# A change to a kernel

A Trainium2 kernel in raw Bass. Each change is traced through the code before it is run; then its result is given, and at the end why.

## The inputs

From the reference program:

~~~python
D_MODEL = 1024
BATCH = 1
SEQ = 128
DEPTH = 4
DEC_BATCH = 1
DEC_SEQ = 256
PAST_LEN = 128
GRID_W = 64
N_MIXERS = 3
N_GMLP_LAYERS = (DEPTH + 2) // 3
N_SSD_LAYERS = (DEPTH + 1) // 3
N_HGRN_LAYERS = DEPTH // 3
ALPHA = (2.0 * DEPTH) ** 0.25
BETA = (8.0 * DEPTH) ** -0.25
LN_EPS = 1e-5
GMLP_CHUNK = 128
GMLP_WIDTH = 2 * D_MODEL
GMLP_GROUPS = 8
GMLP_GROUP_DIM = GMLP_WIDTH // GMLP_GROUPS
SSD_INNER = 2 * D_MODEL
SSD_HEADDIM = 64
SSD_HEADS = SSD_INNER // SSD_HEADDIM
SSD_GROUPS = 4
SSD_STATE = 128
SSD_CONV = 3
SSD_CHUNK = 128
SSD_CONV_DIM = SSD_INNER + 2 * SSD_GROUPS * SSD_STATE
SSD_IN_DIM = SSD_INNER + SSD_CONV_DIM + 2 * SSD_HEADS
HGRN_HEADS = 8
HGRN_KDIM = 128
HGRN_VDIM = D_MODEL // HGRN_HEADS
HGRN_KW = HGRN_HEADS * HGRN_KDIM
HGRN_VW = HGRN_HEADS * HGRN_VDIM
HGRN_CHUNK = 64
HGRN_IN_DIM = 3 * HGRN_KW + 2 * HGRN_VW
N_EXPERTS = 16
N_EXPERT_GROUPS = 4
EXPERTS_PER_GROUP = N_EXPERTS // N_EXPERT_GROUPS
TOP_K = 2
D_EXPERT = 256
~~~

The reference program's inputs, by name, type and shape:

~~~text
x_prompt: float32 [1, 128, 1024]
x_sample: float32 [1, 256, 1024]
state_ssd: float32 [1, 1, 2, 32, 64, 128]
state_hgrn: float32 [1, 1, 2, 8, 128, 128]
c: float32 [1, 1024]
c_ctx: float32 [1024]
w_mod: float32 [4, 1024, 6144]
b_mod: float32 [4, 6144]
ln_g: float32 [4, 2, 1024]
ln_b: float32 [4, 2, 1024]
gmlp_w_in: float32 [2, 1024, 4096]
gmlp_ln_g: float32 [2, 2048]
gmlp_ln_b: float32 [2, 2048]
gmlp_w_s: float32 [2, 8, 128, 128]
gmlp_b_s: float32 [2, 8, 128]
gmlp_w_out: float32 [2, 2048, 1024]
ssd_w_in: float32 [1, 1024, 5184]
ssd_conv_w: float32 [1, 3, 3072]
ssd_conv_b: float32 [1, 3072]
ssd_dt_bias: float32 [1, 2, 32]
ssd_a_log: float32 [1, 2, 32]
ssd_d_skip: float32 [1, 32]
ssd_norm_g: float32 [1, 2048]
ssd_w_out: float32 [1, 2048, 1024]
hgrn_w_in: float32 [1, 1024, 5120]
hgrn_lb_logits: float32 [4, 2, 1024]
hgrn_norm_g: float32 [1, 128]
hgrn_w_out: float32 [1, 1024, 1024]
moe_w_router: float32 [1024, 16]
moe_b_router: float32 [16]
moe_w_gu: float32 [4, 16, 1024, 512]
moe_w_down: float32 [4, 16, 256, 1024]
~~~

## The kernel

This version passes the check below. Parts that the changes do not touch are left out, as marked.

~~~python
import math
from contextlib import ExitStack
import concourse.bass as bass
import numpy as np
from concourse import mybir
F32 = mybir.dt.float32
F32R = mybir.dt.float32r
U32 = mybir.dt.uint32
I32 = mybir.dt.int32
BF16 = mybir.dt.bfloat16
ALU = mybir.AluOpType
ACT = mybir.ActivationFunctionType
AX = mybir.AxisListType
P = 128
# ... lines 15 to 18 left out
NT = T // P
# ... lines 20 to 27 left out
SI = SH * SP_
SSD_IN = 2 * SI + 2 * SG_ * SN + 2 * SH
HH = 8
LEVELS = 7
# ... lines 32 to 35 left out
SPL = 4
# ... lines 37 to 96 left out
    slots, fills, before, held, count, narrow, i = [], [], [], {}, [0] * RING, 0, 0
# ... lines 98 to 117 left out
    def link(self, ins):
        self.n += 1
        ins.then_inc(self.sem, 1)
        self.eng.wait_ge(self.sem, self.n)
def trunk(nc, A, O):
    places, chunk_rows, (slot_of, fill_of, held_before) = stream_plan()
    NCHUNK = len(chunk_rows)
    NSUB = 2 * NCHUNK
    order_of = [s for s in range(NSUB) if chunk_rows[s // 2] > 0]
    nth = [0]
# ... lines 128 to 135 left out
    with ctx:
# ... lines 137 to 161 left out
        ident = fixed("ident", [P, P])
# ... lines 163 to 169 left out
        def ar(name, shape, dt=F32, kb=0.0):
            return at(name, shape, dt, AR + int(kb * KB))
        def yr(name, shape, dt=F32, kb=0.0):
            assert kb * KB + 4 * int(np.prod(shape[1:])) <= 12 * KB, name
            return at(name, shape, dt, yoff + int(kb * KB))
# ... lines 175 to 217 left out
        sg = yr("sg", [P, 2, DE], F32, 0)
        hid = yr("hid", [P, 2, DE], F32, 2)
        hidt = yr("hidt", [P, 2, 2, P], F32, 4)
        srow = yr("srow", [P, T], F32, 6)
        dslot = yr("dslot", [P, NT, P], F32, 7.5)
# ... lines 223 to 226 left out
        xt = ar("xt", [P, NT, SI], F32, 36)
        bt = ar("bt", [P, NT, 4 * SN], F32, 60)
        cb = ar("cb", [P, NT, P], F32, 66)
# ... lines 230 to 248 stand in the diff
        sgy = ar("sgy", [P, 2, T], F32, 81)
        ssq = ar("ssq", [P, 2, T], F32, 84)
        srr = ar("srr", [P, T], F32, 87)
        sout = ar("sout", [P, 2, T], F32, 0)
        s0 = yr("s0", [P, 2, 512], F32, 0)
        s1 = yr("s1", [P, 2, 512], F32, 4)
        xdd = yr("xdd", [P, 2, 512], F32, 8)
# ... lines 256 to 259 left out
        hf_flat = ar("hf", [P, 2 * span + P], F32, 36)
        hk, hf = [a[:, 0:2 * span].rearrange("p (d h t) -> p d h t", d=2, h=HH) for a in (hk_flat, hf_flat)]
# ... lines 262 to 264 left out
        lvl = ar("lvl", [P, LEVELS, P], U32, 72)
        uws = [ar("uw0", [P, 2, T], F32, 76), ar("uw1", [P, 2, T], F32, 79), ar("uw2", [P, 2, T], F32, 85.75)]
        att = yr("att", [P, T], F32, 10)
        hs0 = yr("hs0", [P, 2, HH, P], F32, 0)
        hqe = yr("hqe", [P, 2, LS], F32, 8)
# ... lines 270 to 279 left out
        ps = ctx.enter_context(nc.psum_tensor("ps", [P, 8, 512], F32))
        def bank(b):
            return ps[:, b, 0:T]
# ... lines 283 to 297 left out
        S = {n: sem(n) for n in names}
# ... lines 299 to 302 left out
        def _(sp):
            def load(c, src):
                p = held_before[c]
                if p is None:
                    if slot_of[c] >= RAW:
                        sp.wait_ge(S["sub_done"], nth[2 * c])
                elif chunk_rows[p] > 0:
                    sp.wait_ge(S["sub_done"], nth[2 * p] + 2)
# ... lines 311 to 335 left out
            for j in range(START_MODS):
                load_mod(0, j // 2 + MOD_GROUP * (j % 2))
                if j == 3:
                    sp.dma_start(x[:, :, :], A["x_t"]).then_inc(S["x_in"], 16)
                    sp.dma_start(h32[:, :, 0:LS], A["pos_t"]).then_inc(S["x_in"], 16)
                    sp.dma_start(ident[:, :], A["masks"][:, 0:P]).then_inc(S["x_in"], 16)
                    sp.dma_start(le0[:, :], A["masks"][:, P:2 * P]).then_inc(S["const_in"], 16)
                    sp.dma_start(wrt[:, :, :], A["w_router"].rearrange("(k p) e -> p k e", p=P)).then_inc(S["router_in"], 16)
            for l in range(DEPTH):
# ... lines 345 to 396 left out
                first = {}
# ... lines 398 to 414 left out
        def sb(name, j=0):
            part = places[name]
            return 2 * part[j // 2] + j % 2 if j < 2 * len(part) else 2 * part[-1] + 2 + j - 2 * len(part)
# ... lines 418 to 427 left out
        def act_ssd(act, l, feed):
            for j in range(24):
                s = sb((l, "xs"), j)
                if j == 0:
                    feed(sb((l, "dt")) + 3)
                    act.wait_ge(S["dt_vec"], 1)
                    act.activation(dtw[:, 2, :], dtw[:, 1, :], ACT.Exp).then_inc(S["dt_act"], 1)
                    act.activation(ea[:, :], c_("alog", 0, 64), ACT.Exp).then_inc(S["dt_act"], 1)
                    act.wait_ge(S["dt_vec"], 2)
                    act.activation(dtw[:, 4, :], dtw[:, 3, :], ACT.Ln).then_inc(S["dt_act"], 1)
                    act.wait_ge(S["dt_vec"], 4)
# ... lines 439 to 443 left out
                if j == 3:
                    act.wait_ge(S["acs_done"], 3)
                    act.activation(acst[:, :, :].rearrange("p t n -> p (t n)"), bank(6), ACT.Copy).then_inc(S["dt_act"], 1)
                act.wait_ge(S["sub_done"], nth[s] + 1)
# ... lines 448 to 450 left out
                act.activation(stg[:, j % 2, LC + 3:T + 3], ps[:, j % 4, LC:T], ACT.Copy).then_inc(S["stage_ready"], 1)
# ... lines 452 to 457 left out
            for n in range(15):
                act.wait_ge(S["xpose_done"], n + 1)
                t, g = divmod(n, 5)
                dst = xt[:, t, g * 512:(g + 1) * 512] if g < 4 else bt[:, t, :]
                act.activation(dst, ps[:, 4 + n % 4, :], ACT.Copy).then_inc(S["xpose_read"], 1)
            for g in range(SG_):
                act.wait_ge(S["cb_done"], g + 1)
                act.activation(cb[:, :, :].rearrange("p t n -> p (t n)"), bank(6 + g % 2), ACT.Copy).then_inc(S["cb_read"], 1)
                for d in range(2):
                    act.wait_ge(S["st_done"], 4 * g + d + 1)
                    act.activation(sce[0][:, d, :, :].rearrange("p a b -> p (a b)"), ps[:, 4 + d, :], ACT.Copy).then_inc(S["stout_read"], 1)
                    act.wait_ge(S["stout_read"], 2 * g + d + 1)
                    act.dma_start(O["n_ssd"][d][:, g * 512:(g + 1) * 512],
                                  sce[0][:, d, :, :].rearrange("p a b -> p (a b)")).then_inc(S["st_out"], 16)
                for u in range(6 * g, 6 * g + 6):
                    t = (u % 6) // 2
                    if t:
# ... lines 475 to 479 left out
                        else:
                            act.wait_ge(S["ydone"], u - 1)
                        act.activation(sce[u % 2][:, :, :, :].rearrange("p d r n -> p d (r n)"),
# ... lines 483 to 489 stand in the diff
                        feed(sb((l, "z"), z_of(u - 1)) + 3)
                    if z_act_of(u) is not None:
                        f = z_act_of(u)
                        act.wait_ge(S["sub_done"], nth[sb((l, "z"), f + 1)] + 1)
                        act.activation(ps[:, 4:6, 0:T], ps[:, 4:6, 0:T], ACT.Silu).then_inc(S["z_act"], 2)
            for j in range(17):
                if j % 2 == 0 and j < 8:
                    feed(sb((l, "z"), SCAN_Z + j // 2) + 3)
                if j % 2 == 0 and 2 <= j < 10:
                    f = SCAN_Z + j // 2 - 1
                    act.wait_ge(S["sub_done"], nth[sb((l, "z"), f)] + 1)
                    if f >= SCAN_Z + 2:
                        act.wait_ge(S["gz_ready"], f - 1)
                    act.activation(szt[:, f % 2, :], bank(f % 4), ACT.Silu).then_inc(S["z_act"], 1)
                if j:
# ... lines 505 to 509 left out
                    act.activation(syh[:, j - 1, :], sgy[:, (j - 1) % 2, :], ACT.Copy).then_inc(S["syh_ready"], 1)
            feed(sb((l, "out")) + 3)
            act.wait_ge(S["rms_done"], 16)
            act.activation(srr[:, :], bank(6), ACT.Sqrt, bias=eps[:, 0:1], scale=0.5).then_inc(S["rms_std"], 1)
            for m in range(8):
                feed(sb((l, "out"), 2 * m + 2) + 3)
        def pool_ssd(pool, l, feed):
            pool.memset(stg[:, :, :], 0.0).then_inc(S["conv_pad"], 1)
            feed(sb((l, "z")) + 3)
            for u in range(24):
                if (u % 6) // 2:
# ... lines 521 to 524 left out
                    pool.tensor_tensor(e, e,
                                       bc[:, 4 + g, toks(t)].unsqueeze(1).to_broadcast([P, 8, P]), ALU.mult).then_inc(S["ce_ready"], 1)
                if u % 6 and z_of(u - 1) is not None:
                    feed(sb((l, "z"), z_of(u - 1)) + 3)
            for j in range(16):
                feed(sb((l, "z"), min(SCAN_Z + j // 2, 15)) + 3)
                pool.wait_ge(S["syh_ready"], j + 1)
                pool.tensor_tensor(syl[:, j, :], sgy[:, j % 2, :], syh[:, j, :].bitcast(F32), ALU.subtract).then_inc(S["syl_ready"], 1)
        def pe_ssd(pe, l, claim, release, full, by_token, out_tiles, product, row_blocks, full_block):
# ... lines 534 to 544 left out
            first = [(0, dt_block, 2)]
# ... lines 546 to 550 left out
            for j in range(24):
# ... lines 552 to 556 left out
                if j == 1:
                    pe.wait_ge(S["dt_vec"], 3)
# ... lines 559 to 568 left out
                if j == 2:
                    pe.wait_ge(S["dt_vec"], 4)
                    claim(6, "dt_vec", 5)
                    for t in range(NT):
                        for o in (0, 64):
                            ins = pe.matmul(ps[o:o + 64, 6, toks(t)], acs[:, t, :], ident[:, :], start=True, stop=True)
                    ins.then_inc(S["acs_done"], 1)
            pe.wait_ge(S["dt_act"], 5)
            for n in range(15):
# ... lines 578 to 580 left out
                for i in range(4):
                    src = xs[:, 4 * g + i, toks(t)] if g < 4 else bc[:, i, toks(t)]
                    ins = pe.transpose(ps[:, 4 + n % 4, i * P:(i + 1) * P], src, ident[:, :])
                ins.then_inc(S["xpose_done"], 1)
            pe.wait_ge(S["xbc_ready"], 24)
# ... lines 586 to 595 stand in the diff
                    claim(2 * u, "exp_ready", 24); claim(2 * u + 1, "exp_ready", 24)
                else:
                    pe.wait_ge(S["exp_ready"], u - 1)
                if (u % 6) // 2:
                    sums(u, True).then_inc(S["seg_done"], 1)
            def differ(u):
                t, h0 = (u % 6) // 2, (u // 6) * 8 + (u % 2) * 4
                if t:
                    pe.wait_ge(S["ce_exp"], sum(1 for v in range(u + 1) if (v % 6) // 2))
                for d in range(2):
                    b = ps[:, 2 * (u % 2) + d, :].rearrange("p (r n) -> p r n", r=4)
                    c = d * 32 + h0
                    pe.matmul(b, acst[:, t, :], drop[:, c:c + 4].unsqueeze(2).to_broadcast([P, 4, P]), start=True, stop=False)
                    pe.matmul(b, ident_r[:, :], lim_r[:, d, :].unsqueeze(1).to_broadcast([P, 4, P]), start=False, stop=False)
                sums(u, False).then_inc(S["diff_done"], 1)
            def z_half(f, part):
# ... lines 612 to 619 left out
                if part:
                    ins.then_inc(S["sub_done"], 1)
            for g in range(SG_):
                claim(6 + g % 2, "cb_read", g + 1)
                if g:
                    pe.wait_ge(S["w_ready"], 6 * g)
# ... lines 626 to 636 left out
                if g == 0:
                    pe.wait_ge(S["dt_vec"], 5)
# ... lines 639 to 642 left out
                for u in range(6 * g, 6 * g + 6):
# ... lines 644 to 653 left out
                    pe.wait_ge(S["w_ready"], u + 1)
                    if t:
                        n = sum(1 for v in range(u) if (v % 6) // 2)
                        pe.wait_ge(S["ce_ready"], n + 1)
                        pe.wait_ge(S["s1_ready"], 2 * g + 2)
                    claim(6 + u % 2, "y_read", u + 1)
# ... lines 660 to 666 stand in the diff
                    ins.then_inc(S["ydone"], 1)
                    if z_of(u) is not None:
                        z_half(z_of(u), 1)
                    if u % 6 in (0, 1, 3):
                        differ(u + 2)
            def squares(j):
                pe.wait_ge(S["gsq_ready"], j + 1)
                pe.matmul(bank(6), mean_d[:, :], ssq[:, j % 2, :], start=(j == 0),
                          stop=(j == 15)).then_inc(S["rms_done"], 1)
            claim(6, "rms_std", 1)
            for j in range(16):
                if j % 2 == 0 and j < 8:
# ... lines 679 to 682 left out
                    full(s, bank(f % 4), hh, hl)
# ... lines 684 to 688 left out
        def dve_ssd(dve, l, link, start_residual, residual, out_chunk_mods, mod_take):
            w3 = lambda n: dtw[:, n, :].rearrange("p (t h) -> p t h", t=NT)
            dve.wait_ge(S["sub_done"], nth[sb((l, "dt"))] + 2)
            link(dve.tensor_tensor(w3(0), ps[:, 4, 0:NT * 64].rearrange("p (t h) -> p t h", t=NT),
                                   c_("dtb", 0, 64).unsqueeze(1).to_broadcast([P, NT, 64]), ALU.add))
            link(dve.tensor_scalar(dtw[:, 1, :], dtw[:, 0, :], -1.0, None, ALU.mult))
            dve.tensor_tensor(dtw[:, 1, :], dtw[:, 1, :], dtw[:, 0, :], ALU.min).then_inc(S["dt_vec"], 1)
            dve.wait_ge(S["dt_act"], 1)
            dve.tensor_scalar(dtw[:, 3, :], dtw[:, 2, :], 1.0, None, ALU.add).then_inc(S["dt_vec"], 1)
            dve.wait_ge(S["dt_vec"], 2)
            link(dve.tensor_scalar(dtw[:, 5, :], dtw[:, 3, :], -1.0, None, ALU.add))
            link(dve.tensor_tensor(dtw[:, 5, :], dtw[:, 2, :], dtw[:, 5, :], ALU.subtract))
# ... lines 701 to 705 left out
            dve.scalar_tensor_tensor(out=dta[:, :, :], in0=dt[:, :, :], scalar=-1.0,
                                     in1=ea[:, :].unsqueeze(1).to_broadcast([P, NT, 64]), op0=ALU.mult,
                                     op1=ALU.mult).then_inc(S["dt_vec"], 1)
            dve.wait_ge(S["acs_done"], 2)
            link(dve.tensor_copy(acs[:, :, :].rearrange("p t h -> p (t h)"), ps[:, 4, 0:NT * 64]))
            dve.tensor_tensor(dend[:, :, :].rearrange("p t h -> p (t h)"), ps[:, 5, 0:NT * 64],
                              acs[:, :, :].rearrange("p t h -> p (t h)"), ALU.subtract).then_inc(S["dt_vec"], 1)
            dve.wait_ge(S["dt_act"], 4)
            link(dve.tensor_tensor(dend[:, :, :], dend[:, :, :], dt[:, :, :], ALU.mult))
# ... lines 715 to 727 stand in the diff
                a, n = ctm[:, j % 2, 0:T + 2], T + 2
                link(dve.tensor_scalar(a, stg[:, j % 2, 0:n], c_("convw", j), c_("convb", j), ALU.mult, ALU.add))
                link(dve.scalar_tensor_tensor(out=a, in0=stg[:, j % 2, 1:n + 1], scalar=c_("convw", 24 + j), in1=a, op0=ALU.mult, op1=ALU.add))
                dve.scalar_tensor_tensor(out=a, in0=stg[:, j % 2, 2:n + 2], scalar=c_("convw", 48 + j), in1=a, op0=ALU.mult,
                                         op1=ALU.add).then_inc(S["conv_ready"], 1)
            heads = lambda a, t, d, g: a[:, t, d * 32 + 8 * g:d * 32 + 8 * g + 8].unsqueeze(2).to_broadcast([P, 8, SP_])
            by_head = lambda a: a.rearrange("p (h w) -> p h w", w=SP_)
            def y_out(u):
                t, g, q = (u % 6) // 2, u // 6, u % 2
                dve.wait_ge(S["ydone"], u + 1)
# ... lines 738 to 747 left out
            for g in range(SG_):
                if g:
                    y_out(6 * g - 1)
                for j, (t, d) in enumerate(STATES):
                    if 4 * g + j >= 2:
                        dve.wait_ge(S["st_done"], 4 * g + j - 1)
                    dve.tensor_tensor(by_head(xdd[:, j % 2, :]), by_head(xt[:, t, g * 512:(g + 1) * 512]), heads(dend, t, d, g),
# ... lines 755 to 761 left out
                for u in range(6 * g, 6 * g + 6):
                    t, h0 = (u % 6) // 2, g * 8 + (u % 2) * 4
                    dve.wait_ge(S["exp_ready"], u + 1)
                    dve.wait_ge(S["cb_read"], g + 1)
                    e = se[u % 2]
                    for d in range(2):
                        for r in range(4):
                            h = d * 32 + h0 + r
                            ins = dve.scalar_tensor_tensor(out=e[:, d, r, :], in0=e[:, d, r, :], scalar=dt[:, t, h:h + 1],
                                                           in1=cb[:, t, :], op0=ALU.mult, op1=ALU.mult)
# ... lines 772 to 780 stand in the diff
                        z_gate(z_act_of(u))
            y_out(23)
            dve.wait_ge(S["y_read"], 24)
            for j in range(16):
# ... lines 785 to 796 left out
            for m in range(KD):
                out_chunk_mods(l, m, 1)
                dve.wait_ge(S["sub_done"], nth[sb((l, "out"), 2 * m + 1)] + 1)
                link(dve.tensor_tensor(sout[:, m % 2, :], bank(m % 4), srr[:, :], ALU.mult))
# ... lines 801 to 803 left out
        def act_hgrn(act, l, feed):
# ... lines 805 to 807 left out
            for j in range(8):
                s = sb((l, "q"), j)
                feed(s + 3)
                act.wait_ge(S["sub_done"], nth[s] + 1)
                act.activation(hq[:, j, :], bank(j % 4), ACT.Copy).then_inc(S["q_evac"], 1)
            for j in range(16):
                s = sb((l, "f"), j)
                feed(s + 3)
                act.wait_ge(S["sub_done"], nth[s] + 1)
                act.activation(hk[:, j // 8, j % 8, :], bank(j % 4), ACT.Sigmoid).then_inc(S["f_act"], 1)
            for c in range(4):
                s = sb((l, "i"), 2 * c)
                feed(s + 3)
                act.wait_ge(S["sub_done"], nth[s] + 2)
# ... lines 822 to 824 left out
                if c < 2:
                    act.wait_ge(S["k_ready"], 8 * (c + 1))
                    act.activation(hf[:, c, :, :], hf[:, c, :, :], ACT.Ln).then_inc(S["f_ln"], 1)
            feed(sb((l, "g")) + 3)
            def head_over(h):
                act.wait_ge(S["o_done"], h + 1)
                act.activation(hq[:, h, :], bank(2), ACT.Copy)
                act.activation(hk[:, 1, h, :], bank(2), ACT.Square).then_inc(S["o_read"], 1)
            def key_decay(h, i):
# ... lines 834 to 838 left out
                act.activation(hkh[:, n % 2, :], hf[:, d, h, toks(t)], ACT.Exp, scale=-1.0,
                               bias=hf[:, d, h, last:last + 1]).then_inc(S["kh_exp"], 1)
            def state_decay(h):
                for j in (2, 3):
# ... lines 843 to 846 left out
                    act.activation(hed[:, d:d + 1], hf[:, d, h, last:last + 1], ACT.Exp).then_inc(S["edec_ready"], 1)
            def state_out(h, j):
# ... lines 849 to 851 left out
                act.activation(hsto[j][:, :], ps[:, 6 + j, 0:P], ACT.Copy).then_inc(S["stout_read"], 1)
# ... lines 853 to 858 left out
            for h in range(HH):
                more = h + 1 < HH
                for j in range(LEVELS):
                    n = LEVELS * h + j
                    act.wait_ge(S["u_sub"], n + 1)
                    act.wait_ge(S["w_sub"], n + 1)
# ... lines 865 to 879 stand in the diff
                    if j >= 5 and more:
                        state_out(h + 1, j - 5)
            for j in range(HH - 1):
                act.activation(hf[:, 0, j, :], hf[:, 0, j, :], ACT.Silu).then_inc(S["hg_act"], 1)
            head_over(HH - 1)
# ... lines 885 to 887 left out
            act.wait_ge(S["sub_done"], nth[sb((l, "g"), HH - 1)] + 1)
            act.activation(hf[:, 0, HH - 1, :], bank(GATE_BANK), ACT.Silu).then_inc(S["hg_act"], 1)
            for d in range(2):
                act.wait_ge(hst_out[d], 16 * HH)
            for j in range(HH):
                act.wait_ge(S["hon_ready"], j + 1)
                act.activation(hoh[:, j, :], hon[:, j % 2, :], ACT.Copy).then_inc(S["hoh_ready"], 1)
# ... lines 895 to 897 left out
        GATE_BANK, SUM_COL = 3, 400
# ... lines 899 to 921 left out
        def step_of(m):
            return HL * (m // LEVELS) + m % LEVELS
        def pick_of(g):
            return (HL - JOINT + 1) * (g // HL) + max(0, g % HL - JOINT + 1)
        def pool_hgrn(pool, l, feed):
# ... lines 927 to 932 left out
            def decay(n):
                h, j = n // LEVELS, LEVELS - 1 - n % LEVELS
# ... lines 935 to 937 left out
                pool.tensor_tensor(out, crossed(h, j), border(h, j, True), ALU.subtract).then_inc(S["w_sub"], 1)
            decay(0)
            for n in range(LEVELS * HH):
                h, j = divmod(n, LEVELS)
                if n + 1 < LEVELS * HH:
                    decay(n + 1)
                pool.wait_ge(S["u_exp"], n + 1)
                W = uw_slot(n)[:, 1, :]
                pool.tensor_tensor(W, W, hq[:, h, :], ALU.mult).then_inc(S["wq_ready"], 1)
                if j == 4:
                    pool.wait_ge(S["qe_exp"], h + 1)
                    pool.tensor_tensor(hqe[:, :, :], hqe[:, :, :], hq[:, h, LC:T].unsqueeze(1).to_broadcast([P, 2, LS]),
                                       ALU.mult).then_inc(S["qe_ready"], 1)
                if h and j == LEVELS - 1:
                    feed(sb((l, "g"), h) + 3)
            for j in range(8):
                pool.wait_ge(S["hoh_ready"], j + 1)
                pool.tensor_tensor(hol[:, j, :], hon[:, j % 2, :], hoh[:, j, :].bitcast(F32), ALU.subtract).then_inc(S["hol_ready"], 1)
        def pe_hgrn(pe, l, claim, release, full, by_token, out_tiles, mod_sum, product, row_blocks, full_block):
            first = []
            for part, n, name in (("q", 8, "q_evac"), ("f", 16, "f_act")):
                for j in range(n):
# ... lines 960 to 962 left out
                    if part == "q" and j < 4:
                        first.append((max(0, j - 1), full_block(s, bank(j)), 1))
                        if j == 3:
                            row_blocks(l, *first)
                    else:
                        full(s, bank(j % 4), hh, hl)
# ... lines 969 to 983 left out
            def gate_step(h, k):
                s = sb((l, "g"), h)
                if k == 0:
                    pe.wait_ge(S["lo_ready"], nth[s] + 1)
                    if h:
                        pe.wait_ge(S["g_evac"], h)
                w = slice(k * P, (k + 1) * P)
                ins = product(bank(GATE_BANK), whi[:, nth[s] % SPL, w], wlo[:, nth[s] % SPL, w], hh[:, k, :], hl[:, k, :], k == 0, k == KD - 1)
                if k == KD - 1:
                    ins.then_inc(S["sub_done"], 1)
# ... lines 994 to 1000 left out
            def turn(h, i):
                n = 4 * h + i
                pe.wait_ge(S["kh_ready"], n + 1)
                if n >= 2:
                    pe.wait_ge(S["khT_read"], n - 1)
                pe.transpose(ps[:, 4 + n % 2, 0:P], hkh[:, n % 2, :], ident[:, :]).then_inc(S["khT_done"], 1)
            def state(h, i):
                n, (t, d) = 4 * h + i, STATES[i]
                pe.wait_ge(S["khT_read"], n + 1)
                if i >= 2:
                    pe.wait_ge(S["stout_read"], 2 * SG_ + 2 * h + i - 1)
                elif h:
                    pe.wait_ge(S["hs1_ready"], 2 * h - 1 + i)
                pe.matmul(ps[:, 6 + n % 2, 0:P], hkt[:, n % 2, :], hv[:, t, h * P:(h + 1) * P], start=True,
                          stop=True).then_inc(S["hst_done"], 1)
            def output(h):
# ... lines 1017 to 1021 left out
                hc = slice(h * P, (h + 1) * P)
# ... lines 1023 to 1029 left out
            for i in range(4):
                turn(0, i)
                if i:
                    state(0, i - 1)
            state(0, 3)
            for n in range(NS):
                h, j = divmod(n, HL)
                if j < LEVELS:
                    pe.wait_ge(S["uw_ready"], LEVELS * h + j + 1)
                    pe.wait_ge(S["wq_ready"], LEVELS * h + j + 1)
                    U, W = uw_slot(LEVELS * h + j)[:, 0, :], uw_slot(LEVELS * h + j)[:, 1, :]
# ... lines 1041 to 1043 left out
                for c in range(0, T, width):
                    t, r = divmod(c, P)
                    o, cut = ps[r:r + width, pick_of(n) % 2, c:c + width], slice(c, c + width)
                    if j < LEVELS:
                        ins = pe.matmul(o, U[:, cut], W[:, cut], start=True, stop=True)
                    else:
                        pe.matmul(o, hk[:, 0, h, cut], hq[:, h, cut], start=True, stop=False)
# ... lines 1051 to 1068 stand in the diff
                         (4, ("khT_read", 32)), (5, ("khT_read", 32)), (6, ("hs1_ready", 16)), (7, ("hs1_ready", 16))):
                release[b] = (S[v[0]], v[1])
            pe.wait_ge(S["rr_ready"], 1)
            for h in range(HH):
                claim(h % 4, "hon_ready", h + 1)
                for t in range(NT):
                    ins = pe.matmul(ps[:, h % 4, toks(t)], hrr[:, t, h:h + 1].to_broadcast([P, P]), ident[:, :], start=True, stop=True)
                ins.then_inc(S["bc_done"], 1)
            out_tiles(l, hoh, hol, 1, "hol_ready", 0)
        def dve_hgrn(dve, l, link, start_residual, residual, out_chunk_mods, mod_take, mod_chunk):
# ... lines 1079 to 1083 left out
            link(dve.tensor_tensor(lbt2[:, 0:64].rearrange("p (i c) -> p i c", i=DEPTH), c_("lbl", 0, 64).rearrange("p (i c) -> p i c", i=DEPTH),
                                   e(4).unsqueeze(1).to_broadcast([P, DEPTH, 16]), ALU.subtract))
# ... lines 1086 to 1113 left out
            def key(h, i):
                n, (t, d) = 4 * h + i, STATES[i]
                dve.wait_ge(S["kh_exp"], n + 1)
                dve.tensor_tensor(hkh[:, n % 2, :], hkh[:, n % 2, :], hk[:, d, h, toks(t)], ALU.mult).then_inc(S["kh_ready"], 1)
            def key_turned(h, i):
                n = 4 * h + i
                dve.wait_ge(S["khT_done"], n + 1)
                if n >= 2:
                    dve.wait_ge(S["hst_done"], n - 1)
                dve.tensor_copy(hkt[:, n % 2, :], ps[:, 4 + n % 2, 0:P]).then_inc(S["khT_read"], 1)
# ... lines 1124 to 1129 left out
            def produce(g):
# ... lines 1131 to 1134 left out
                dve.tensor_tensor(out, border(h, j), paired(hf_flat, h, j), ALU.subtract).then_inc(S["u_sub"], 1)
# ... lines 1136 to 1141 left out
            def pick(g):
# ... lines 1143 to 1152 left out
                else:
                    mask = lvl[:, LEVELS - 1 - j, :] if j < LEVELS else ident[:, :].bitcast(U32)
                    ins = dve.copy_predicated(a3, mask.unsqueeze(1).to_broadcast([P, NT, P]), src)
                ins.then_inc(S["lv_read"], 1)
            for i in range(4):
                key(0, i)
                key_turned(0, i)
# ... lines 1160 to 1162 left out
            for g in range(NS):
                h, j = divmod(g, HL)
                m = LEVELS * h + j
                if j < LEVELS:
                    if m + 2 < LEVELS * HH:
                        produce(m + 2)
                    if m + 1 < LEVELS * HH:
                        complete(m + 1)
                if j in (2, 3):
                    if h:
# ... lines 1173 to 1182 stand in the diff
                    dve.wait_ge(S["hstd"], 1)
                    dve.reciprocal(hrr[:, :, :], hrt[:, :, :]).then_inc(S["rr_ready"], 1)
                dve.wait_ge(S["hg_act"], j + 1)
                dve.wait_ge(S["o_read"], j + 1)
                dve.tensor_tensor(hq[:, j, :], hq[:, j, :], hf[:, 0, j, :], ALU.mult).then_inc(S["gated"], 1)
            for j in range(HH):
# ... lines 1189 to 1192 left out
                dve.scalar_tensor_tensor(out=hon[:, j % 2, :], in0=hq[:, j, :], scalar=c_("hng", 0), in1=bank(j % 4), op0=ALU.mult,
# ... lines 1194 to 1196 left out
            for m in range(KD):
                out_chunk_mods(l, m, 2)
                dve.wait_ge(S["sub_done"], nth[sb((l, "out"), m)] + 1)
                residual(l, m, bank(m % 4), 16)
                for group in sums_after(l, m):
                    mod_take(group)
        def split_waits(eng, n):
            c = order_of[n] // 2
            chunk_in(eng, c)
            if n >= SPL:
                eng.wait_ge(S["sub_done"], n - SPL + 1)
# ... lines 1208 to 1223 left out
        def _(act):
            fed = [0]
            def high(n):
                s0 = order_of[n]
                split_waits(act, n)
                act.activation(split_sub(whi, s0), raw_sub(s0), ACT.Copy).then_inc(S["hi_ready"], 1)
            def feed(upto):
                first = min(upto - SPL + 1, NSUB)
# ... lines 1232 to 1234 left out
            def layer_norm(q, last=False):
# ... lines 1236 to 1239 left out
                act.activation(std[:, :], bank(5), ACT.Sqrt, bias=eps[:, 0:1]).then_inc(S["std_ready"], 1)
# ... lines 1241 to 1243 left out
                for k in range(KD):
# ... lines 1245 to 1247 left out
                    if w and not last:
                        act.wait_ge(S["h32_ready"], 8 * (q + 1) + k + 1)
                        act.activation(hh[:, k, :], h32[:, k, :], ACT.Copy).then_inc(S["hh_ready"], 1)
            def gmlp(l):
                u = l // 3
                for c in range(8):
                    s = sb((l, "v"), 2 * c)
                    feed(s + 3)
                    act.wait_ge(S["sub_done"], nth[s] + 2)
# ... lines 1257 to 1262 left out
                def product_high(j):
                    act.wait_ge(S["s32_ready"], 16 * u + j + 1)
                    act.activation(gsh[:, j, :], gs32[:, j % 2, :], ACT.Copy).then_inc(S["sh_ready"], 1)
                for j in range(16):
                    s = sb((l, "u"), j)
                    feed(s + 3)
                    act.wait_ge(S["sub_done"], nth[s] + 1)
                    if j >= 4:
                        act.wait_ge(S["s32_ready"], 16 * u + j - 3)
                    act.activation(gu[:, j % 4, :], bank(j % 4), ACT.Gelu).then_inc(S["u_evac"], 1)
# ... lines 1273 to 1279 left out
            def experts(l):
                n0 = STEPS * l
                def tokens_high(i):
                    act.wait_ge(S["tok_done"], 6 * l + i + 1)
                    act.activation(thi[:, i % NT, (i // NT) * 512:(i // NT) * 512 + 512], ps[:, i % 4, :], ACT.Copy).then_inc(S["thi_ready"], 1)
                def hidden_over(s):
# ... lines 1286 to 1288 left out
                    act.activation(hidt[:, s % 2, :, :].rearrange("p a n -> p (a n)"), ps[:, 2, (s % 2) * DE:(s % 2 + 1) * DE],
                                   ACT.Copy).then_inc(S["hidt_ready"], 1)
                def window_high(w):
                    act.wait_ge(S["moe_used"], used[places[l, "D"][EG * w + EG - 1]])
                    for h in range(2):
                        act.activation(ohi[:, w, 512 * h:512 * h + 512], ps[:, OUT_BANKS[w % 2][h], :], ACT.Copy).then_inc(S["ohi_ready"], 1)
# ... lines 1295 to 1298 left out
                for k in range(KD):
                    b = 2 * ((k + 1) % 2)
                    act.wait_ge(S["gather_done"], 16 * l + 2 * k + 1)
                    act.activation(xg[:, 0:NG, k, :], ps[:, b, :].rearrange("p (w n) -> p w n", n=P), ACT.Copy).then_inc(S["xg_ready"], 1)
                    act.wait_ge(S["gather_done"], 16 * l + 2 * k + 2)
                    act.activation(xg[:, NG:NW, k, :], ps[:, b + 1, 0:(NW - NG) * P].rearrange("p (w n) -> p w n", n=P),
                                   ACT.Copy).then_inc(S["xg_ready"], 1)
# ... lines 1306 to 1323 left out
            for k in range(KD):
                act.wait_ge(S["h32_ready"], k + 1)
                act.activation(hh[:, k, :], h32[:, k, :], ACT.Copy).then_inc(S["hh_ready"], 1)
# ... lines 1327 to 1340 left out
        def _(pool):
            fed = [0]
            def low(n):
                s0 = order_of[n]
                pool.wait_ge(S["hi_ready"], n + 1)
                pool.tensor_tensor(split_sub(wlo, s0), raw_sub(s0), split_sub(whi, s0).bitcast(F32),
                                   ALU.subtract).then_inc(S["lo_ready"], 1)
            def feed(upto):
                first = min(upto - SPL + 1, NSUB)
# ... lines 1350 to 1352 left out
            def hidden_low(n):
                for k in range(KD):
                    pool.wait_ge(S["hh_ready"], 8 * n + k + 1)
                    pool.tensor_tensor(hl[:, k, :], h32[:, k, :], hh[:, k, :].bitcast(F32),
                                       ALU.subtract).then_inc(S["hl_ready"], 1)
            def gmlp(l):
                u = l // 3
                for j in range(16):
                    feed(min(sb((l, "u"), j) + 6, sb((l, "u"), 15) + 3))
                    pool.wait_ge(S["sh_ready"], 16 * u + j + 1)
                    pool.tensor_tensor(gsl[:, j, :], gs32[:, j % 2, :], gsh[:, j, :].bitcast(F32),
                                       ALU.subtract).then_inc(S["sl_ready"], 1)
            def experts(l):
                pool.wait_ge(S["sub_done"], nth[2 * places[l, "out"][-1] + 2])
# ... lines 1367 to 1380 left out
            pool.tensor_tensor(below[:, :], le0[:, :], ident[:, :], ALU.subtract).then_inc(S["below_set"], 1)
# ... lines 1382 to 1394 left out
        def _(pe):
# ... lines 1396 to 1404 left out
            def full(s0, out, rhi, rlo, k0=0, first=True, last=True, arrives=None):
# ... lines 1406 to 1411 left out
                ins.then_inc(S["sub_done"], 1)
            def by_token(s0, outs, arrives=None):
                pair = lambda w, k: w[:, nth[s0] % SPL:nth[s0] % SPL + 2, k * P:(k + 1) * P]
# ... lines 1415 to 1423 left out
                ins.then_inc(S["sub_done"], 2)
            def row_blocks(q, *tiles):
                for step in range(KD + tiles[-1][0]):
                    if step < KD:
                        pe.wait_ge(S["hl_ready"], 8 * q + step + 1)
                    for behind, block, subs in tiles:
                        if 0 <= step - behind < KD:
                            ins = block(step - behind)
                            if step - behind == KD - 1:
                                ins.then_inc(S["sub_done"], subs)
# ... lines 1434 to 1438 left out
            def token_block(s0, outs):
                pair = lambda w, k: w[:, nth[s0] % SPL:nth[s0] % SPL + 2, k * P:(k + 1) * P]
# ... lines 1441 to 1504 left out
            def gmlp(l):
                u = l // 3
                for c in range(8):
# ... lines 1508 to 1511 left out
                    if l and c == 0:
                        first = token_block(s, [ps[:, t, 0:256] for t in range(NT)])
# ... lines 1514 to 1546 left out
            def experts(l):
# ... lines 1548 to 1598 left out
                pe.matmul(bank(6), ones[:, :], dslot[:, :, :].rearrange("p t n -> p (t n)"), start=True, stop=True).then_inc(S["srow_done"], 1)
# ... lines 1600 to 1678 left out
        def _(dve):
# ... lines 1680 to 1700 left out
            def mod_take(group):
                l, g = divmod(group, 6)
                dve.wait_ge(S["mod_summed"], group + 1)
                dve.tensor_tensor(mods[:, l % 2, 8 * g:8 * g + 8, :], ps[:, 7, 0:16].rearrange("p (j c) -> p j c", c=2),
                                  c_("bmod", 48 * l + 8 * g, 8).unsqueeze(2).to_broadcast([P, 8, 2]), ALU.add).then_inc(S["mod_read"], 1)
# ... lines 1706 to 1723 left out
            def layer_norm(q, last=False):
# ... lines 1725 to 1728 left out
                for j in range(4):
                    dve.tensor_tensor(y[:, 2 * j:2 * j + 2, :], y[:, 2 * j:2 * j + 2, :],
                                      bank(6).unsqueeze(1).to_broadcast([P, 2, T]), ALU.subtract).then_inc(S["diff_ready"], 1)
# ... lines 1732 to 1754 left out
            def gmlp(l):
# ... lines 1756 to 1794 left out
                for m in range(KD):
                    out_chunk_mods(l, m, 1)
                    dve.wait_ge(S["sub_done"], nth[sb((l, "out"), 2 * m + 1)] + 1)
# ... lines 1798 to 1800 left out
            def route(l):
# ... lines 1802 to 1837 left out
                dve.tensor_reduce(slot[:, :], sv(3), AX.X, ALU.add).then_inc(S["slot_ready"], 1)
# ... lines 1839 to 1845 left out
                dve.tensor_tensor(dslot[:, :, :], ident[:, :].unsqueeze(1).to_broadcast([P, NT, P]),
                                  slot[:, :].unsqueeze(2).to_broadcast([P, NT, P]), ALU.mult).then_inc(S["dslot_ready"], 1)
# ... lines 1848 to 1866 left out
                dve.tensor_tensor(cw8[:, :, EG:2 * EG], sv(6), cw8[:, :, 0:EG].bitcast(F32), ALU.subtract).then_inc(S["cw_ready"], 1)
            def tokens_low(l, i):
                dve.wait_ge(S["thi_ready"], 2 * NT * l + i + 1)
                a = slice((i // NT) * 512, (i // NT) * 512 + 512)
                dve.tensor_tensor(tlo[:, i % NT, a], ps[:, i % 4, :], thi[:, i % NT, a].bitcast(F32), ALU.subtract).then_inc(S["tlo_ready"], 1)
            def experts(l):
# ... lines 1873 to 1879 left out
                dve.tensor_copy(srow[:, :], bank(6)).then_inc(S["srow_ready"], 1)
                dve.wait_ge(S["cws_ready"], l + 1)
                def window_low(w):
                    for h in range(2):
                        dve.wait_ge(S["ohi_ready"], 2 * (NW * l + w) + h + 1)
                        dve.tensor_tensor(olo[:, w, 512 * h:512 * h + 512], ps[:, OUT_BANKS[w % 2][h], :],
                                          ohi[:, w, 512 * h:512 * h + 512].bitcast(F32), ALU.subtract).then_inc(S["olo_ready"], 1)
# ... lines 1887 to 1957 left out
    ar, ac = r[:, None] * freq[None, :], col[:, None] * freq[None, :]
# ... lines 1959 to 2000 left out
~~~

## The check

Each version is built for the chip and then run in the instruction-level simulator with its race detector on. The run must end, and the outputs must be finite and agree with the reference within bounds. A version can fail by a data race, a semaphore race, a deadlock, NaN or inf, wrong values, a read of memory that it has not written, or a refusal by the build. The simulator fills memory that was never written with NaN and refuses most reads of bytes that still belong to an earlier tile.

## Change 1, to the kernel above

~~~diff
--- before.py
+++ after.py
@@ -230,19 +230,20 @@
         tri = ar("tri", [P, 2, P], F32, 72)
         lim = ar("lim", [P, 2, P], F32, 73)
         lim_r = ar("lim_r", [P, 2, P], F32R, 73)
-        pick = ar("pick", [P, 64], F32R, 71.5)
+        pick = ar("pick", [P, 32], F32R, 71.5)
+        side = ar("side", [P, 2], F32, 71.625)
         drop = ar("drop", [P, 64], F32R, 71.75)
         ident_r = ar("ident_r", [P, P], F32R, 72)
         acst = ar("acst", [P, NT, P], F32R, 74.75)
+        pair = ar("pair", [P, NT, 2, P], F32R, 85.75)
         dt = ar("dt", [P, NT, 64], F32, 74)
         dta = ar("dta", [P, NT, 64], F32, 74.75)
         acs = ar("acs", [P, NT, 64], F32, 75.5)
         dend = ar("dend", [P, NT, 64], F32, 76.25)
         edec = ar("edec", [P, NT, 64], F32, 77)
         ea = ar("ea", [P, 64], F32, 77.75)
-        se = [ar("se0", [P, 2, 4, P], F32, 78), ar("se1", [P, 2, 4, P], F32, 67.5)]
-        sce = [ar("sce0", [P, 2, 4, P], F32, 82), yr("sce1", [P, 2, 4, P], F32, 8)]
-        swt = ar("swt", [P, 4, P], F32, 86)
+        se = [ar("se0", [P, 2, 4, P], F32, 77.75), ar("se1", [P, 2, 4, P], F32, 67.5)]
+        sce = [ar("sce0", [P, 2, 4, P], F32, 81.75), yr("sce1", [P, 2, 4, P], F32, 8)]
         stg = ar("stg", [P, 2, T + 4], F32, 78)
         ctm = ar("ctm", [P, 2, T + 4], F32, 82)
         szt = ar("szt", [P, 2, T], F32, 78)
@@ -483,7 +484,7 @@
                                        ps[:, 2 * (u % 2):2 * (u % 2) + 2, :], ACT.Exp).then_inc(S["ce_exp"], 1)
                     act.wait_ge(S["diff_done"], u + 1)
                     if u >= 2:
-                        act.wait_ge(S["w_ready"], u - 1)
+                        act.wait_ge(S["ydone"], u - 1)
                     act.activation(se[u % 2][:, :, :, :].rearrange("p d r n -> p d (r n)"),
                                    ps[:, 2 * (u % 2):2 * (u % 2) + 2, :], ACT.Exp).then_inc(S["exp_ready"], 1)
                     if u % 6 and z_of(u - 1) is not None:
@@ -586,10 +587,10 @@
             def sums(u, first):
                 t, h0 = (u % 6) // 2, (u // 6) * 8 + (u % 2) * 4
                 for d in range(2):
-                    for r in range(4):
-                        h = d * 32 + h0 + r
-                        ins = pe.matmul(ps[:, 2 * (u % 2) + d, r * P:(r + 1) * P], pick[:, h:h + 1].to_broadcast([P, P]),
-                                        acst[:, t, :], start=first, stop=(first or r == 3))
+                    for r in (0, 2):
+                        c = (d * 32 + h0 + r) // 2
+                        ins = pe.matmul(ps[:, 2 * (u % 2) + d, r * P:(r + 2) * P], pick[:, c:c + 1].to_broadcast([P, P]),
+                                        pair[:, t, :, :].rearrange("p r n -> p (r n)"), start=first, stop=(first or r == 2))
                 return ins
             def seg(u):
                 if u < 2:
@@ -660,7 +661,7 @@
                     for r in range(4):
                         o = ps[64 * (r % 2):64 * (r % 2) + 64, 6 + u % 2, (r // 2) * P:(r // 2 + 1) * P]
                         hc = slice((4 * q + r) * SP_, (4 * q + r + 1) * SP_)
-                        ins = pe.matmul(o, xt[:, t, g * 512 + hc.start:g * 512 + hc.stop], swt[:, r, :], start=True, stop=(t == 0))
+                        ins = pe.matmul(o, xt[:, t, g * 512 + hc.start:g * 512 + hc.stop], se[u % 2][:, 0, r, :], start=True, stop=(t == 0))
                         if t:
                             pe.matmul(o, (s0 if t == 1 else s1)[:, 0, hc], sce[u % 2][:, 0, r, :], start=False, stop=False)
                             ins = pe.matmul(o, (s1 if t == 1 else s0)[:, 1, hc], sce[u % 2][:, 1, r, :], start=False, stop=True)
@@ -715,13 +716,20 @@
             dve.wait_ge(S["ssd_in"], 32)
             link(dve.tensor_copy(lim_r[:, :, :], lim[:, :, :]))
             link(dve.tensor_copy(ident_r[:, :], ident[:, :]))
-            link(dve.tensor_tensor(pick[:, :], ident[:, 0:64], ident[:, 64:P], ALU.add))
-            link(dve.tensor_scalar(drop[:, :], pick[:, :].bitcast(F32), -1.0, None, ALU.mult))
+            link(dve.tensor_scalar(drop[:, :], ident[:, 0:64], -1.0, None, ALU.mult))
+            link(dve.tensor_tensor(drop[:, :], drop[:, :].bitcast(F32), ident[:, 64:P], ALU.subtract))
+            by_pair = drop[:, :].bitcast(F32).rearrange("p (c r) -> p c r", r=2)
+            link(dve.scalar_tensor_tensor(out=pick[:, :], in0=by_pair[:, :, 0], scalar=-1.0, in1=by_pair[:, :, 1], op0=ALU.mult,
+                                          op1=ALU.subtract))
+            link(dve.tensor_reduce(side[:, :], ident[:, :].rearrange("p (c r) -> p r c", r=2), AX.X, ALU.add))
             for j in range(24):
                 if j == 3:
                     dve.wait_ge(S["dt_act"], 6)
-                    dve.tensor_tensor(acst[64:P, :, :].rearrange("p t n -> p (t n)"), bank(6)[64:P, :],
-                                      acst[64:P, :, :].rearrange("p t n -> p (t n)").bitcast(F32), ALU.subtract).then_inc(S["dt_vec"], 1)
+                    link(dve.tensor_tensor(acst[64:P, :, :].rearrange("p t n -> p (t n)"), bank(6)[64:P, :],
+                                           acst[64:P, :, :].rearrange("p t n -> p (t n)").bitcast(F32), ALU.subtract))
+                    for r in range(2):
+                        ins = dve.tensor_scalar(pair[:, :, r, :], acst[:, :, :].bitcast(F32), side[:, r:r + 1], None, ALU.mult)
+                    ins.then_inc(S["dt_vec"], 1)
                 dve.wait_ge(S["stage_ready"], j + 1)
                 if j >= 2:
                     dve.wait_ge(S["xbc_ready"], j - 1)
@@ -772,9 +780,7 @@
                     link(ins)
                     if u % 6 == 3 and z_act_of(u) is not None:
                         z_gate(z_act_of(u))
-                    if u:
-                        dve.wait_ge(S["ydone"], u)
-                    dve.tensor_tensor(swt[:, :, :], e[:, 0, :, :], e[:, 1, :, :], ALU.add).then_inc(S["w_ready"], 1)
+                    dve.tensor_tensor(e[:, 0, :, :], e[:, 0, :, :], e[:, 1, :, :], ALU.add).then_inc(S["w_ready"], 1)
                     if u % 6:
                         y_out(u - 1)
                     if u % 6 == 5 and z_act_of(u) is not None:
@@ -865,15 +871,15 @@
                     uw = uw_slot(n)
                     act.activation(uw[:, :, :], uw[:, :, :], ACT.Exp).then_inc(S["u_exp"], 1)
                     if j == 0:
-                        if h:
-                            act.wait_ge(S["sub_done"], nth[sb((l, "g"), h - 1)] + 1)
-                            act.activation(hf[:, 0, h - 1, :], bank(GATE_BANK), ACT.Copy).then_inc(S["g_evac"], 1)
                         state_decay(h)
+                    if j == 1 and h:
+                        act.wait_ge(S["sub_done"], nth[sb((l, "g"), h - 1)] + 1)
+                        act.activation(hf[:, 0, h - 1, :], bank(GATE_BANK), ACT.Copy).then_inc(S["g_evac"], 1)
                     if j < 4 and more:
                         key_decay(h + 1, j)
+                    if j == 3 and h:
+                        head_over(h - 1)
                     if j == 2:
-                        if h:
-                            head_over(h - 1)
                         act.activation(hqe[:, :, :], hf[:, :, h, LC:T], ACT.Exp).then_inc(S["qe_exp"], 1)
                     if h and j == 4:
                         feed(sb((l, "g"), h) + 3)
@@ -1051,18 +1057,20 @@
                         ins = pe.matmul(o, hk[:, 1, h, cut], hq[:, h, cut], start=False, stop=True)
                 ins.then_inc(S["lv_done"], 1)
                 if j == 0 and h:
-                    state(h, 3)
                     output(h - 1)
-                gate_step(h, j)
+                if j:
+                    gate_step(h, j - 1)
+                if j == LEVELS:
+                    gate_step(h, LEVELS)
                 if j == 4 and h:
                     square_sums(h - 1)
                 if h + 1 < HH:
-                    if 2 <= j <= 5:
-                        turn(h + 1, j - 2)
-                    if 4 <= j <= 5:
+                    if 1 <= j <= 4:
+                        turn(h + 1, j - 1)
+                    if 3 <= j <= 4:
+                        state(h + 1, j - 3)
+                    if 6 <= j <= 7:
                         state(h + 1, j - 4)
-                    if j == 7:
-                        state(h + 1, 2)
             output(HH - 1)
             square_sums(HH - 1)
             for b, v in ((0, ("lv_read", pick_of(NS))), (1, ("lv_read", pick_of(NS))), (2, ("hstd", 1)), (3, ("hg_act", HH)),
@@ -1173,10 +1181,10 @@
                         dve.wait_ge(S["o_done"], h)
                     carry(h, j)
                 if h + 1 < HH:
-                    if 3 <= j <= 6:
-                        key_turned(h + 1, j - 3)
-                    if 1 <= j <= 4:
-                        key(h + 1, j - 1)
+                    if 2 <= j <= 5:
+                        key_turned(h + 1, j - 2)
+                    if 0 <= j <= 3:
+                        key(h + 1, j)
                 pick(g)
             for j in range(HH):
                 if j == HH - 1:
~~~

### Trace

**Step 1. Hunks in order.**
1. `pick` shrinks to [P,32]. New are `side` [P,2] at 71.625 and `pair` [P,NT,2,P] at 85.75. `se0` moves to 77.75, `sce0` to 81.75, and `swt` goes.
2. `act_ssd`: the exp into `se[u % 2]` waits `ydone` u-1 instead of `w_ready` u-1.
3. `sums`: two 256-column matmuls per `d`, from `pick` and `pair`, banks 2(u%2)+d.
4. PE y matmul reads `se[u % 2][:, 0, r, :]` instead of `swt`.
5. DVE builds `drop`, `pick`, `side` and `pair`; the `dt_vec` increment moves to the second `pair` write.
6. DVE sums `e` in place; the wait on `ydone` u goes.
7. `act_hgrn`: `g_evac` moves from j=0 to j=1, `head_over` from j=2 to j=3.
8. `pe_hgrn`: gate steps lag one, turns come at j=1..4, states at 3, 4, 6, 7.
9. `dve_hgrn`: `key_turned` and `key` come one step earlier.

**Step 2. Space.** (u % 6)//2 gives t = 0..2, so NT=3 and T=384. `pair` is 3·2·128·4 = 3072 bytes, 85.75 to 88.75, the end `uw2` already has. `se0` is 77.75–81.75, `sce0` 81.75–85.75, `pick` 71.5–71.625, and `side` is 8 bytes, below `drop` at 71.75. `se1` ends at 71.5. Does `ea` (77.75–78) meet `se0`? `ea` is last read for `dta`, which raises `dt_vec`; PE waits `dt_vec` on the way to the first difference, and the exp waits `diff_done`. Ordered.

**Step 3. Values of the picks.** `drop` = -ident[:,0:64] - ident[:,64:P], that is -1 where p%64=c. `pick[p,c]` = -drop[2c] - drop[2c+1], that is 1 where p%64 is 2c or 2c+1. `side[p,r]` is 1 where p%2=r. Each producer is linked before its reader. For u=2, d=1, r=2: c=(32+0+2)//2=17, whose columns give heads 34 and 35 in two 128-column halves. The old loop gave h=34, 35 there too. Multiplying by 0 or 1 keeps the high and low parts exact. In `differ`, the first matmul starts the whole bank, and both sums accumulate with the last stopping. The numbers agree.

**Step 4. `pair` ordering.** The fifth `dt_vec` increment now sits on the r=1 write, after r=0 on the strictly FIFO DVE queue. PE has `pe.wait_ge(S["dt_vec"], 5)` at g=0, which guarded the old `acst` read. In the tail `ssq` (84–87) overlaps `pair`, but ACT gets there only after `diff_done` 24.

**Step 5. `se` in place.** Exp u overwrites what y(u-2) reads; `ydone` ≥ u-1 counts y(0)..y(u-2). For u=4: y(2) needs `w_ready` 3, from exp 2, so there is no cycle. The last slot-0 use is u=22: `szt` (78–81) is written after `sub_done` of z block SCAN_Z, issued on PE after y(23), and the Trainium skill's TensorE page has matmuls completing in program order. `sgy` follows `y_out(23)`. The removed `ydone` wait guarded `swt`, which is gone; `y_out` keeps its own. Sound.

**Step 6. HGRN turns and states.** Could the earlier schedule deadlock? DVE step j runs key(h+1,j) after `complete(m+1)`, which needs ACT's exp j+1, hence after key_decay(h+1,j). PE step 1 turn 0 uses key 0 from DVE step 0. PE step 3 state 0 needs `key_turned(h+1,0)` and carry(h,2), both at DVE step 2. Step 4 state 1 needs DVE step 3. Steps 6 and 7 need `stout_read` from ACT j=5 and j=6. State order stays 0,1,2,3, so counts hold. No cycle shows.

**Step 7. Gate.** For j=1..7, k is 0..6, then k=7 also at j=7: eight products. k=0 at (h,1) waits `g_evac` h, which ACT raises at (h,1) after `sub_done` of gate h-1, finished at PE (h-1,7). Closed.

**Step 8. `head_over` moved behind the `hqe` exp.** `head_over(h-1)` begins `act.wait_ge(S["o_done"], h + 1)` on its argument, thus `o_done` ≥ h. Formerly at j=2 it stood right before `act.activation(hqe[:, :, :], hf[:, :, h, LC:T], ACT.Exp)`. Now that write runs at j=2 and the wait comes at j=3. `hqe` has one buffer, [P,2,LS]. Pool multiplies it by `hq` and raises `qe_ready`; its consumer is the head output product, whose body is left out, but nothing else takes that query tile. `output(h-1)` runs at PE (h,0). Does another wait still order it before ACT's write at (h,2)?

**Step 9. Middle heads.** For h=3, `more` holds, and `key_decay(h+1,2)` runs before the `hqe` line. It overwrites `hkh` slot 0 and so must follow turn(4,0), at PE (3,1), after output(2) in PE order. Its wait line is left out, but the slot reuse requires that order. Middle heads are probably covered.

**Step 10. Last head.** For h=7, `more` is False, so there is no `key_decay`. ACT's printed waits up to (7,2) are:
- `u_sub` and `w_sub` for n=51;
- `sub_done` of gate 6, raised at PE (6,7), before output(6) at (7,0).

`u_sub` 52 comes from DVE `produce(51)` at step (7,0). That reuses a slot last read by level 48 at PE step 54, and the preceding pick reaches at most PE step 55. `decay(51)` on Pool has the same slot to reuse, and comes before Pool waits for level 50's exp. DVE's `o_done` wait sits at its step (7,2), after this `produce`. None reaches output(6), at PE step 56. The body of `state_decay(7)` is left out; its evident job is `hed` for carry, not `hqe`. So ACT's write of `hqe` for head 7 and PE's read of `hqe` for head 6 have nothing printed between them.

**Step 11. Other effects of the move.** `square_sums(h-1)` at PE step 4 needs `o_read`, now from ACT (h,3). key_decay(h+1,3) before it needs only turn 1, at PE step 2. `output(h)` at (h+1,0) has `o_read` in time. No cycle.

**Step 12. Weighing.** The SSD half holds. In HGRN the moved `head_over` took the `o_done` wait away from the `hqe` overwrite; turns hide this until head 7, where none remain. A race detector should report the unordered write and read there, whatever the timing. The reserve is an unseen wait in `state_decay` or the level helpers. Forecast: a data race on `hqe`.

Verdict before the run: it fails with a data race (chance of passing: 17 in 100).

### Result

The version failed with a data race.

~~~text
RaceCondition: Single-core race (core 0)
WRITE(hqe_161) without proper synchronization with prior op READ(hqe_161) which is PE instruction #6391, but this WRITE is only synchronized with PE instructions through #6383.
Prior Instruction I-13438 :  PE Matmult out=[dt.float32@ps_set+1152:[[4096, 128], [1, 128]]] in=[dt.float32@hqe_161_set+256:[[512, 128], [1, 128]], dt.float32@hs1_164_set+128:[[256, 128], [1, 128]]] start_tensor_calc=False stop_tensor_calc=True tile_size=(128, 128) tile_position=(0, 0) 
Current Instruction I-3838 : ACT Activation out=[dt.float32@hqe_161_set:[[512, 128], [1, 512]]] in=[dt.float32@hf_151_set+2816:[[6272, 128], [3072, 2], [1, 256]], 0, 1, 0] func=ActivationFunctionType.Exp  update:S[qe_exp]++1
~~~

## Trying a fix

Steps 8 and 10 found this fault. The ACT write I-3838 reads `hf` from 2816 = 7·384 + 128, so its head is 7; the PE read I-13438, #6391, adds into bank 2 for head 6. ACT had followed PE only through #6383. The `hqe` write needs its own `o_done` wait.

~~~diff
--- before.py
+++ after.py
@@ -881,4 +881,6 @@
                         head_over(h - 1)
                     if j == 2:
+                        if h:
+                            act.wait_ge(S["o_done"], h)
                         act.activation(hqe[:, :, :], hf[:, :, h, LC:T], ACT.Exp).then_inc(S["qe_exp"], 1)
                     if h and j == 4:
~~~

Before head h writes `hqe`, ACT now waits for `o_done` h, the count that `head_over(h - 1)` asked for at j=2 before the change. PE raises it at (h, 0), which needs nothing from ACT's later steps, so no cycle is expected. `head_over` keeps its new place at j=3, and no count or space changes. The remaining risk is a second race in the shifted turns, states or gate, hidden by this first one. Chance of passing: 85 in 100.

The patched version passed the check.

The run confirms that an `o_done` wait before the `hqe` exp closes the race; the patched version was not run on a chip. It cures the fault. ACT again waits for `output(h - 1)` at j=2, so that part of the move's slack is given up, while the copies stay at j=3. Head 6 and the raise at (h, 0) rest on left-out lines of `output`. Moving `head_over` back to j=2 would also order the write.

## Why change 1 failed

`hqe` is a single buffer, so its next write must follow its last read. Before the change the wait inside `head_over(h-1)` stood just before the exp and protected it as well as the copy out of bank 2. The rule is from the code and the Trainium skill's architecture page: engines are ordered only by semaphores, and an unsynchronised shared access is a real hazard. A chip could therefore overwrite the query before PE reads it (not run).

The trace in hindsight. The forecast before the run was right. Step 10 decided it: level 51 is (7,2), level 48 is PE step 54, and `output(6)` is at step 56. Step 9 rested on a left-out wait inside `key_decay`, and step 10 on the left-out lines of `state_decay` (its last line, the exp into `hed`, is printed) and on the reuse of the three slots; the sync limit in the message closes the head 7 doubt. The patched version keeps the SSD half and the turn schedule, so those closures stand in the simulator.

To carry over. When a wait-carrying helper is moved to a later step, list every read or write on that engine between the old place and the new one that its wait ordered, including reuse of a single buffer. Then test each kind of loop trip, and above all those, here the last, where conditional helpers that add incidental ordering are skipped.
